# A change to a kernel

A Trainium2 kernel in raw Bass. Each change is traced through the code before it is run; then its result is given, and at the end why.

## The inputs

From the reference program:

~~~python
D_MODEL = 2048
BATCH = 1
SEQ = 256
DEPTH = 1
DEC_BATCH = 8
DEC_SEQ = 4
PAST_LEN = 2048
PAGE_SIZE = 128
N_BRANCH = 3
BRANCH_W = 3 * D_MODEL // 8
DK_A = 128
DV_A = 128
H_A = BRANCH_W // DV_A
CONV_W = 4
CHUNK_A = 64
DK_B = 64
DV_B = 128
H_B = BRANCH_W // DV_B
GLA_RANK = 16
GLA_NORMALIZER = 16.0
CHUNK_B = 16
N_C = 64
H_C = BRANCH_W // N_C
DECAY_LORA = 64
AAA_LORA = 64
GATE_LORA = 128
GN_EPS = 64e-5
D_FF = 5504
NORM_EPS = 1e-6
QKV_A = 2 * H_A * DK_A + H_A * DV_A
A_COLS = (QKV_A, H_A * DV_A, H_A, H_A)
B_COLS = (H_B * DK_B, H_B * DK_B, H_B * DV_B, H_B * DV_B, GLA_RANK)
C_COLS = (BRANCH_W, BRANCH_W, BRANCH_W, DECAY_LORA, AAA_LORA, GATE_LORA)
N_A = sum(A_COLS)
N_B = sum(B_COLS)
N_CC = sum(C_COLS)
N_GATE = N_BRANCH * D_MODEL
IN_COLS = (N_A, N_B, N_CC, N_GATE)
N_IN = sum(IN_COLS)
kernel_name = 'hybrid_gdn_gla_rwkv7_macaron_step'
~~~

The reference program's inputs, by name, type and shape:

~~~text
x_prompt: float32 [1, 256, 2048]
x_sample: float32 [8, 4, 2048]
state_gdn: float32 [1, 8, 6, 128, 128]
state_gdn_conv: float32 [1, 8, 3, 2304]
state_gla: float32 [1, 8, 6, 64, 128]
state_rwkv: float32 [1, 8, 12, 64, 64]
state_rwkv_shift: float32 [1, 8, 1, 2560]
w_in: float32 [1, 2048, 14108]
conv_a: float32 [1, 4, 2304]
a_log: float32 [1, 6]
dt_bias: float32 [1, 6]
gdn_norm: float32 [1, 128]
gla_gk_up: float32 [1, 16, 384]
gla_gk_bias: float32 [1, 384]
gla_norm: float32 [1, 128]
rwkv_mu: float32 [1, 2560]
rwkv_w0: float32 [1, 768]
rwkv_w_up: float32 [1, 64, 768]
rwkv_a0: float32 [1, 768]
rwkv_a_up: float32 [1, 64, 768]
rwkv_g_up: float32 [1, 128, 768]
rwkv_k_k: float32 [1, 768]
rwkv_k_a: float32 [1, 768]
rwkv_r_k: float32 [1, 768]
rwkv_ln_w: float32 [1, 768]
rwkv_ln_b: float32 [1, 768]
w_branch: float32 [1, 3, 768, 2048]
w_out: float32 [1, 2048, 2048]
norm_ff1: float32 [1, 2048]
w_ff1_up: float32 [1, 2048, 11008]
w_ff1_down: float32 [1, 5504, 2048]
norm_mix: float32 [1, 2048]
norm_ff2: float32 [1, 2048]
w_ff2_up: float32 [1, 2048, 11008]
w_ff2_down: float32 [1, 5504, 2048]
norm_final: float32 [2048]
~~~

## The kernel

This version passes the check below. Parts that the changes do not touch are left out, as marked.

~~~python
import math
from contextlib import ExitStack
import concourse.bass as bass
from concourse import mybir
F32 = mybir.dt.float32
F32R = mybir.dt.float32r
ALU = mybir.AluOpType
ACT = mybir.ActivationFunctionType
ADD, SUB, MUL = ALU.add, ALU.subtract, ALU.mult
P = 128
D = 2048
KD = D // P
TP, NSEQ, TS = 256, 8, 4
NT = TP + NSEQ * TS
# ... lines 15 to 17 left out
BW = 768
BT = BW // P
RANK, DLORA = 16, 64
# ... lines 21 to 25 left out
CP, CS = 32, TS
BLOCKS = ((0, 128, CP), (128, 128, CP), (256, 32, CS))
# ... lines 28 to 34 left out
R_FF1, R_MIX, R_FF2, R_FIN, R_MU, R_W0, R_A0, R_KK, R_KA, R_RK, R_LNW, R_LNB, R_GDN, R_GLA = (
    0, 16, 32, 48, 64, 84, 90, 96, 102, 108, 114, 120, 126, 127)
# ... lines 37 to 40 left out
        ph.append(dict(name=name, n=per_body, times=times, groups=groups))
    def ff(f):
        for h, tiles in enumerate(HALVES):
# ... lines 44 to 65 left out
PLAN = plan()
# ... lines 67 to 73 left out
def build(nc, i, o):
    ctx = ExitStack()
    with ctx:
        base = (nc.sbuf_base + 63) // 64 * 64
        class Map:
            def __init__(self, at, end):
                self.at, self.end = (at + 31) // 32 * 32, end
            def __call__(self, name, shape, dt=F32):
                t = nc.alloc_sbuf_tensor_at(name, shape, dt, offset=self.at)
                n = 4
                for s in shape[1:]:
                    n *= s
                self.at += (n + 31) // 32 * 32
                assert self.at <= self.end, (name, self.at, self.end)
                return t
        fixed = Map(base, nc.sbuf_usable_end)
        x = fixed("x", [P, KD, NT])
        xh = fixed("xh", [P, KD, NT], F32R)
        xl = fixed("xl", [P, KD, NT], F32R)
# ... lines 93 to 100 left out
        low = fixed("low", [P, 2, NT])
# ... lines 102 to 113 left out
        arena0 = fixed.at
        y_at = nc.sbuf_usable_end // 64 * 64 - 3 * BT * NT * 4
# ... lines 116 to 119 left out
        xrow = stage("xrow", [P, 3, D])
        prow = stage("prow", [P, 2, P])
# ... lines 122 to 128 stand in the diff
        merged = mmap("merged", [P, KD, NT])
        tmp = Map(hid.at, y_at)
        work = tmp("work", [P, 2, NT])
        prodt = tmp("prodt", [P, 2, NT])
# ... lines 133 to 139 stand in the diff
        ps = ctx.enter_context(nc.psum_tensor("ps", [P, 8, 512], F32))
        sems = {}
        def sem(name):
            if name not in sems:
                sems[name] = ctx.enter_context(nc.semaphore(name))
            return sems[name]
# ... lines 146 to 149 left out
        acc_empty = sem("acc_empty")
# ... lines 151 to 159 left out
        def source(name, s, it):
# ... lines 161 to 170 left out
            if name.startswith("in"):
                g = 8 if name.endswith("t") else 2 * it + s // 4
                c0 = {"A": 0, "B": COL_B, "C": COL_C}[name[2]]
                return w_in[:, k:k + 4, bass.ds(g * 256 + c0, 256)], 4
            if name == "out":
# ... lines 176 to 182 stand in the diff
            return it * p["per"][q] + (p["base"][q] + s // RING)
# ... lines 184 to 189 left out
        def turns(eng, p, body, unrolled=False):
# ... lines 191 to 193 left out
            else:
# ... lines 195 to 200 stand in the diff
            at = woven.get(engine, 0)
            woven[engine] = min(at + units, WOVEN_REST)
            return [divmod(u, 4) for u in range(at, woven[engine])]
        def sp_program(sp):
            for b, (t0, n, _) in enumerate(BLOCKS):
                src = i["x_prompt"][0][t0:t0 + n] if b < 2 else i["x_sample"].rearrange("b t d -> (b t) d")
                sp.dma_start(xrow[0:n, b, :], src).then_inc(sem("x_landed"), 16)
            for name in ORDER:
                p = PLAN[name]
                def body(it):
                    for s in range(p["n"]):
# ... lines 212 to 221 left out
                        else:
                            dst = raw[:, q, 0:kk * 256].rearrange("p (k n) -> p k n", k=kk)
                            parts = [(dst[:, a:b, :], src[:, a:b, :]) for a, b in ((kk // 2, kk), (0, kk // 2))]
                        sp.wait_ge(lo_ready[q], use(p, s, it) + 1)
                        for dst, src in parts:
# ... lines 227 to 243 stand in the diff
                pe.matmul(out, w, rh, start=start, stop=False)
                pe.matmul(out, w, rl, start=False, stop=False)
                return pe.matmul(out, wl, rh, start=False, stop=stop)
            def phase(name):
                p = PLAN[name]
                down, br = name.startswith("down"), name == "branch"
                pe.wait_ge(acc_empty, p["group0"])
                def body(it):
                    for s in range(p["n"]):
                        q = s % RING
                        pe.wait_ge(lo_ready[q], use(p, s, it) + 2)
                        if down:
                            for m in range(8):
                                g = it * 4 + (p["group0"] + m // 2)
                                if s == 0 and m % 2 == 0:
                                    pe.wait_ge(acc_empty, g - 3)
# ... lines 260 to 263 left out
                        size = 2 if br else 4
                        g, r = s // size, s % size
# ... lines 266 to 273 stand in the diff
                                               yh[:, y0 + k, :], yl[:, y0 + k, :],
# ... lines 275 to 283 left out
            def weave(units):
                for j, k in woven_units("pe", units):
                    name, it, s = WOVEN_SLOTS[j]
                    p, q, r = PLAN[name], s % RING, s % 4
                    if k == 0 and r == 0:
                        pe.wait_ge(acc_empty, p["group0"] + it * p["groups"] + s // 4)
                    if k == 0:
                        pe.wait_ge(lo_ready[q], use(p, s, it) + 2)
                    for c in range(2):
                        mm = three(ps[:, 6 + c, 0:NT], q, (2 * k + c) * P, xh[:, 4 * r + k, :],
                                   xl[:, 4 * r + k, :], r == 0 and k == 0, r == 3 and k == 3)
                    if k == 3:
# ... lines 296 to 311 stand in the diff
                if name == "inC":
                    pe_mixC(pe, weave)
                    pe_mixA(pe, weave)
# ... lines 315 to 328 stand in the diff
            f, h = int(name[4]), int(name[5])
# ... lines 330 to 348 left out
        def pe_norm(pe, n):
            for k in range(KD):
                pe.wait_ge(sem("sq_ready"), n * KD + k + 1)
                pe.matmul(ps[:, 7, 0:NT], ones[:, :], sq[:, k % 2, :], start=k == 0,
                          stop=k == KD - 1).then_inc(sem("sq_used"), 1)
        def act_program(act):
# ... lines 355 to 359 left out
            def phase(name):
                p = PLAN[name]
                size = {"up": 4, "do": p["n"], "br": 2}.get(name[0:2], 4)
                def body(it):
                    for s in range(p["n"]):
# ... lines 365 to 371 left out
                        if name.startswith("up"):
# ... lines 373 to 375 left out
                            act.wait_ge(acc_empty, G + 1)
                            m = HALVES[int(name[3])] - 1 if name.endswith("t") else it * 2 + g
                            act.activation(hidh[:, bass.ds(m, 1), :], prodt[:, 0:1, :],
                                           ACT.Copy).then_inc(hid_hi, 1)
                        if name == "branch" and g % 3 == 0:
# ... lines 381 to 386 stand in the diff
                    name, it, s = WOVEN_SLOTS[j]
                    p, q = PLAN[name], s % RING
                    if k == 0:
                        split(ahead(p, s, it))
                    if k < 3 or s % 4 < 3:
                        continue
                    g = it * p["groups"] + s // 4
                    G = p["group0"] + g
                    n = G - PLAN["inA"]["group0"]
                    act.wait_ge(multiplied[q], use(p, s, it) + 2)
                    if n:
                        act.wait_ge(sem("kept_stored"), 16 * n)
                    else:
                        act.wait_ge(sem("consts"), 2)
                    if name == "inA":
                        act.activation(kept[:, :, GAP:SEQW], ps[:, 6:8, 0:TP], ACT.Copy)
                        act.activation(kept[:, :, SEQW:PW].rearrange("p c (b t) -> p c b t", t=GAP + TS)[:, :, :, GAP:],
                                       ps[:, 6:8, TP:NT].rearrange("p c (b t) -> p c b t", t=TS),
                                       ACT.Copy).then_inc(acc_empty, 1)
                        dst, src = projA[:, 2 * g:2 * g + 2, :], kept[:, :, :]
                    else:
                        act.activation(kept[:, :, 0:NT], ps[:, 6:8, 0:NT], ACT.Copy).then_inc(acc_empty, 1)
                        m = n - GROUPS_A
                        dst = (projB[:, 2 * m:2 * m + 2, :] if name != "gate" else
                               gatesD[:, g // 8, g % 8 * 2 * NT:(g % 8 * 2 + 2) * NT].rearrange("p (c t) -> p c t", c=2))
                        src = kept[:, :, 0:NT]
                    act.wait_ge(acc_empty, G + 1)
                    act.dma_start(dst, src).then_inc(sem("kept_stored"), 16)
# ... lines 415 to 418 left out
            for name in ORDER:
                if name == "low":
# ... lines 421 to 429 stand in the diff
                    act_mixC(act, weave)
# ... lines 431 to 434 left out
        def act_split(act, src, dst, n, done):
            for k in range(n):
                act.activation(dst[:, k, :], src[:, k, :], ACT.Copy).then_inc(done, 1)
        def act_setup(act):
            pass
        def act_norm(act, n):
            groups = (2, PLAN["low"]["group0"], PLAN["up10"]["group0"],
                      PLAN[LAST]["group0"] + 8)[n]
            act.wait_ge(acc_empty, groups)
# ... lines 444 to 456 left out
        def dve_program(dve):
# ... lines 458 to 462 left out
            def phase(name):
                p = PLAN[name]
                size = {"up": 4, "do": p["n"], "br": 2}.get(name[0:2], 4)
                def body(it):
                    for s in range(p["n"]):
# ... lines 468 to 497 left out
                        elif name == "low":
                            dve.wait_ge(multiplied[q], use(p, s, it) + 2)
                            dve.tensor_copy(low[:, :, :], ps[:, 0:2, 0:NT]).then_inc(acc_empty, 1)
                        elif name.startswith("in"):
# ... lines 502 to 510 left out
                            cp.then_inc(acc_empty, 1)
                        elif name == "branch":
                            n, m = g % 3, (it * 2 + g // 3) * 2
                            dve.wait_ge(multiplied[q], use(p, s, it) + 2)
# ... lines 515 to 536 stand in the diff
                split((s, 0))
            dve_norm(dve, 0)
            for name in ORDER:
                if name == "low":
# ... lines 541 to 551 stand in the diff
                    dve_mixC(dve, weave)
                    dve_mixA(dve, weave)
# ... lines 554 to 565 stand in the diff
            dve.wait_ge(sem("par_turned"), 1)
            dve.tensor_copy(par1[:, :], ps[:, 0, 0:P]).then_inc(acc_empty, 1)
            dve.tensor_copy(par2[:, :], ps[:, 1, 0:75]).then_inc(acc_empty, 1)
# ... lines 569 to 575 left out
        def dve_norm(dve, n):
            dve.wait_ge(sem("sq_used"), KD * (n + 1))
# ... lines 578 to 588 left out
                    dve.wait_ge(sem("xn_ready"), n * KD + k - 1)
# ... lines 590 to 598 left out
                              SUB).then_inc(sem("xn_ready"), 1)
# ... lines 600 to 602 left out
            def link(self, ins):
                self.n += 1
                ins.then_inc(sem(self.name), 1)
                self.eng.wait_ge(sem(self.name), self.n)
            def mark(self, ins, step):
                self.done[step] = self.done.get(step, 0) + 1
                ins.then_inc(sem(step), 1)
                if self.name != "pe_chain":
                    self.eng.wait_ge(sem(step), self.done[step])
            def need(self, step, by=1):
                self.needed[step] = self.needed.get(step, 0) + by
                self.eng.wait_ge(sem(step), self.needed[step])
# ... lines 615 to 621 left out
        proj = Map(arena0, y_c)("proj", [P, 24, PW])
# ... lines 623 to 691 left out
        def bc(ap, axis, size):
            ap = ap.unsqueeze(axis)
# ... lines 694 to 700 stand in the diff
# ... lines 701 to 747 left out
        def dve_solve(dve, t, n, weave):
# ... lines 749 to 781 left out
# ... lines 782 to 790 stand in the diff
            pool.dma_start(wloraC[0:64, :], i["rwkv_w_up"][0]).then_inc(sem("lora_landed"), 16)
            pool.dma_start(wloraC[64:128, :], i["rwkv_a_up"][0]).then_inc(sem("lora_landed"), 16)
            pool.dma_start(srowC[0:8, :], i["state_rwkv_shift"][0].rearrange("b o n -> (b o) n")).then_inc(sem("lora_landed"), 16)
# ... lines 794 to 800 left out
            for g in range(2):
# ... lines 802 to 805 left out
                stored += 2
# ... lines 807 to 818 stand in the diff
                                   ts["so8"][64 * par:64 * par + 64, :, :]).then_inc(sem("out_stored"), 16)
                stored += 2
                pool.wait_ge(sem("out_stored"), 16 * stored)
# ... lines 822 to 826 left out
        def pe_mixC(pe, weave):
            e = on(pe, "pe_chain")
            pe.wait_ge(acc_empty, PLAN["inA"]["group0"])
# ... lines 830 to 855 left out
            for b in range(3):
                m, n, c, nch, t0, _ = kind(b)
# ... lines 858 to 863 stand in the diff
                            h = slice(64 * par, 64 * par + 64)
# ... lines 865 to 962 left out
# ... lines 963 to 969 stand in the diff
# ... lines 970 to 979 left out
        def cums(cs, p0, b, tiles=3):
# ... lines 981 to 984 left out
        def act_mixC(act, weave):
# ... lines 986 to 1008 left out
            for b in range(3):
                m, n, c, nch, t0, _ = kind(b)
                t = tC[b // 2]
                for g in range(2):
                    inc, exc, _, _, last = cums(csC, 3 * g, b)
# ... lines 1014 to 1025 stand in the diff
                    e.mark(cp, "C_tok_kept")
# ... lines 1027 to 1034 left out
                    else:
                        for p in range(3):
                            weave(U["s0t"])
# ... lines 1038 to 1046 stand in the diff
            e.mark(act.activation(sq_[:, :, :], sq_[:, :, :], ACT.Exp, scale=-0.5), "fin_rs")
        def dve_mixC(dve, weave):
            e = on(dve, "dve_chain")
            dve.wait_ge(acc_empty, PLAN["inA"]["group0"])
# ... lines 1051 to 1096 left out
            for b in range(3):
# ... lines 1098 to 1102 left out
                for g in range(2):
# ... lines 1104 to 1108 left out
                    e.link(dve.tensor_tensor(C("ai"), exc, mid, SUB))
# ... lines 1110 to 1112 left out
                    kk_, bb_ = kkC[:, p0:p0 + 3, t0:t0 + n], bbC[:, p0:p0 + 3, t0:t0 + n]
# ... lines 1114 to 1125 stand in the diff
                        mb = lambda k: bc(m[k][:, :], 1, 3)
# ... lines 1127 to 1183 left out
                            dve.nop().then_inc(sem("C_sd_used"), 1)
# ... lines 1185 to 1214 left out
            weave(U["fin"])
# ... lines 1216 to 1226 stand in the diff
                if p < 5:
# ... lines 1228 to 1237 left out
            dve.nop().then_inc(sem("mixer_done"), 1)
        startA = arena0 + 24 * PW * 4
        preA = Map(startA, y_a)
        rowsA = preA("rowsA", [27, 2304])
# ... lines 1242 to 1270 left out
        sqG = finA("sqG", [P, BT, NT])
# ... lines 1272 to 1281 stand in the diff
            pool.dma_start(o["conv_p"][0, 0], rowsA[0:3, :]).then_inc(sem("out_stored"), 16)
            pool.dma_start(o["conv_s"][0].rearrange("b j n -> (b j) n"), rowsA[3:27, :]).then_inc(sem("out_stored"), 16)
            stored += 2
            pool.wait_ge(sem("out_stored"), 16 * stored)
# ... lines 1286 to 1289 left out
            pool.wait_ge(sem("out_stored"), 16 * stored)
# ... lines 1291 to 1294 left out
        def sample_states(pool, e, stored, t, count, tag, src, dst):
# ... lines 1296 to 1299 left out
            for h in range(count):
                e.need("s_new")
                pool.dma_start(dst(h), t["s0", h % 2][:, :, :]).then_inc(sem("out_stored"), 16)
                stored += 1
                pool.wait_ge(sem("out_stored"), 16 * stored)
                if h + 2 < count:
                    load(h + 2)
            pool.nop().then_inc(sem("s_stored"), 1)
# ... lines 1308 to 1313 stand in the diff
            e.mark(mm, "A_hist")
            e.need("A_last")
            for m in range(18):
# ... lines 1317 to 1322 stand in the diff
# ... lines 1323 to 1326 left out
            for b in range(3):
# ... lines 1328 to 1373 left out
                else:
                    for h in range(6):
# ... lines 1376 to 1389 left out
                                           t["um"][:, 4 * k:4 * k + 4, :], start=True, stop=True)
# ... lines 1391 to 1397 stand in the diff
                mm = pe.matmul(ps[:, h, 0:NT], ones[:, :], sq_[:, h, :], start=True, stop=True)
# ... lines 1399 to 1404 stand in the diff
                e.need("A_conv")
                e.link(act.activation(proj[:, m, 0:TP], cvA[:, m % 2, 0:TP], ACT.Silu))
                e.mark(act.activation(proj[:, m, TP:NT].rearrange("p (b t) -> p b t", t=TS),
# ... lines 1408 to 1413 stand in the diff
                e.mark(act.activation(sqA[:, :, :], sqA[:, :, :], ACT.Exp, scale=-0.5), "fin_rs")
                weave(U["head"])
            for b in range(3):
# ... lines 1417 to 1436 left out
                else:
                    for h in range(6):
# ... lines 1439 to 1452 stand in the diff
                e.link(dve.tensor_copy(proj[:, m, SEQW:PW].rearrange("p (b t) -> p b t", t=7)[:, :, 0:GAP],
# ... lines 1454 to 1463 left out
            for m in range(18):
# ... lines 1465 to 1469 left out
                for j in (1, 2):
# ... lines 1471 to 1476 stand in the diff
            dve.wait_ge(sem("A_rows_stored"), 1)
# ... lines 1478 to 1491 left out
            for b in range(3):
# ... lines 1493 to 1512 left out
                e.link(dve.tensor_copy(R("gc"), ps[0:n, 1, 0:6]))
# ... lines 1514 to 1553 left out
                else:
                    for h in range(6):
# ... lines 1556 to 1566 left out
                        yy = ybuf[:, YA + h, t0:t0 + n]
# ... lines 1568 to 1580 stand in the diff
        startB = arena0 + 18 * PW * 4
        mapB = Map(startB, y_at)
# ... lines 1583 to 1589 stand in the diff
# ... lines 1590 to 1605 left out
        sqB = Map(startB, y_at)("sqB", [P, BT, NT])
        def pool_B(pool, e, stored):
            pool.wait_ge(sem("mixer_done"), 2)
# ... lines 1609 to 1615 stand in the diff
                               tB[0]["s"][64 * par:64 * par + 64, :, :]).then_inc(sem("out_stored"), 16)
            stored += 2
            pool.wait_ge(sem("out_stored"), 16 * stored)
# ... lines 1619 to 1622 left out
# ... lines 1623 to 1632 stand in the diff
# ... lines 1633 to 1660 left out
                else:
                    for p in range(3):
# ... lines 1663 to 1676 left out
# ... lines 1677 to 1689 stand in the diff
                inc, _, _, _, last = cums(csB, 0, b)
# ... lines 1691 to 1708 left out
                else:
                    for p in range(3):
                        e.need("B_ss_os")
                        for par in range(2):
# ... lines 1713 to 1730 stand in the diff
# ... lines 1731 to 1737 left out
            for b in range(3):
# ... lines 1739 to 1772 left out
                else:
                    for p in range(3):
# ... lines 1775 to 1786 left out
                        for par in range(2):
# ... lines 1788 to 1791 left out
                            else:
# ... lines 1793 to 1807 stand in the diff
# ... lines 1808 to 1888 left out
    arrays, ins, outs = {}, {}, {}
# ... lines 1890 to 1892 left out
        ins[name] = nc.dram_tensor(f"in_{name}", a.shape, mybir.dt.from_np(a.dtype), kind="ExternalInput").ap()
# ... lines 1894 to 1898 left out
~~~

## The check

Each version is built for the chip and then run in the instruction-level simulator with its race detector on. The run must end, and the outputs must be finite and agree with the reference within bounds. A version can fail by a data race, a semaphore race, a deadlock, NaN or inf, wrong values, a read of memory that it has not written, or a refusal by the build. The simulator fills memory that was never written with NaN and refuses most reads of bytes that still belong to an earlier tile.

## Change 1, to the kernel above

~~~diff
--- before.py
+++ after.py
@@ -122,7 +122,8 @@
         ymap = Map(y_at, nc.sbuf_usable_end)
         ybuf = ymap("ybuf", [P, 3 * BT, NT])
         YB, YA, YC = 0, BT, 2 * BT
-        ysp = Map(arena0, y_at)
+        BRANCHES, Y_OF = (0, 2, 1), (YA, YC, YB)
+        ysp = Map(y_at - 2 * 3 * BT * NT * 4, y_at)
         yh = ysp("yh", [P, 3 * BT, NT], F32R)
         yl = ysp("yl", [P, 3 * BT, NT], F32R)
         mmap = Map(y_at, nc.sbuf_usable_end)
@@ -133,7 +134,9 @@
         sq = tmp("sq", [P, 2, NT])
         rstd = tmp("rstd", [P, NT])
         normed = tmp("normed", [P, 2, NT])
-        gates = tmp("gates", [P, 2, 3, 2 * NT])
+        bmap = Map(arena0, ysp.at)
+        gates = bmap("gates", [P, 2, 3, 2 * NT])
+        gated = bmap("gatedY", [P, 2, NT])
         projA = nc.dram_tensor("projA", (P, 24, PW), F32, kind="Internal").ap()
         projB = nc.dram_tensor("projB", (P, 18, NT), F32, kind="Internal").ap()
         gatesD = nc.dram_tensor("gatesD", (P, 3, KD * NT), F32, kind="Internal").ap()
@@ -176,7 +179,7 @@
                 return w_out[:, k:k + 4, bass.ds((2 * it + s // 4) * 256, 256)], 4
             if name == "gate":
                 return w_in[:, k:k + 4, bass.ds((2 * it + s // 4) * 256 + COL_GATE, 256)], 4
-            pair, n, r = s // 6, s // 2 % 3, s % 2
+            pair, n, r = s // 6, BRANCHES[s // 2 % 3], s % 2
             return w_branch[:, n, 3 * r:3 * r + 3, bass.ds((2 * it + pair) * 256, 256)], 3
         def use(p, s, it):
             q = s % RING
@@ -195,6 +198,7 @@
                 with eng.Fori(0, p["times"]) as it:
                     body(it)
         LAST = ORDER[-1]
+        NORMED = ("up00", "low", "up10")
         WOVEN_REST = 4 * len(WOVEN_SLOTS)
         woven = {}
         def woven_units(engine, units):
@@ -227,17 +231,19 @@
                             sp.dma_start(dst, src).then_inc(landed[q], 16)
                         if name == "branch" and s % 6 == 1:
                             pair = s // 6
-                            sp.wait_ge(sem("mixer_done"), 2)
+                            sp.wait_ge(sem("B_whole"), 1)
                             sp.wait_ge(sem("kept_stored"), 16 * (GROUPS_A + GROUPS_B + GROUPS_G))
                             sp.wait_ge(acc_empty, it * 6 + (p["group0"] + 3 * pair - 3))
                             sp.dma_start(gates[:, pair, :, :],
                                          gatesD[:, :, bass.ds(it * (4 * NT) + 2 * pair * NT, 2 * NT)]).then_inc(sem("gates_landed"), 16)
                 turns(sp, p, body)
-            for b, (t0, n, _) in enumerate(BLOCKS):
-                dst = o["y_prompt"][0][t0:t0 + n] if b < 2 else o["y_sample"].rearrange("b t d -> (b t) d")
-                sp.wait_ge(sem("rows_out"), 4 * (b + 1))
-                sp.dma_start(dst, xrow[0:n, b, :]).then_inc(sem("stored"), 16)
-            sp.wait_ge(sem("stored"), 48)
+            for kq in range(4):
+                cols = slice(kq * 512, (kq + 1) * 512)
+                for b, (t0, n, _) in enumerate(BLOCKS):
+                    dst = o["y_prompt"][0][t0:t0 + n] if b < 2 else o["y_sample"].rearrange("b t d -> (b t) d")
+                    sp.wait_ge(sem("rows_out"), 3 * kq + b + 1)
+                    sp.dma_start(dst[:, cols], xrow[0:n, b, cols]).then_inc(sem("stored"), 16)
+            sp.wait_ge(sem("stored"), 12 * 16)
         def pe_program(pe):
             def three(out, q, col, rh, rl, start, stop):
                 w, wl = hi[:, q, col:col + P], lo[:, q, col:col + P]
@@ -266,8 +272,14 @@
                         G = it * p["groups"] + (p["group0"] + g)
                         if r == 0:
                             pe.wait_ge(acc_empty, G - 1)
+                        if s < 4 and name in NORMED:
+                            pe.wait_ge(sem("xn_ready"), KD * NORMED.index(name) + 4 * (s + 1))
+                        if name == "out" and s < 4:
+                            pe.wait_ge(sem("merged_ready"), 2 * s + 2)
                         if br:
-                            y0 = (YA, YB, YC)[g % 3] + 3 * r
+                            y0 = Y_OF[g % 3] + 3 * r
+                            if s < 6:
+                                pe.wait_ge(sem("y_ready"), 3 * (s + 1))
                             for k in range(3):
                                 for c in range(2):
                                     mm = three(ps[:, g % 2 * 2 + c, 0:NT], q, (2 * k + c) * P,
@@ -296,16 +308,10 @@
                         mm.then_inc(multiplied[q], 1)
             pe_setup(pe)
             for name in ORDER:
-                if name in ("up00", "low", "up10"):
-                    n = ("up00", "low", "up10").index(name)
-                    pe_norm(pe, n)
-                    pe.wait_ge(sem("xn_ready"), KD * (n + 1))
-                if name == "out":
-                    pe.wait_ge(sem("merged_ready"), KD)
+                if name in NORMED:
+                    pe_norm(pe, NORMED.index(name))
                 if name in WOVEN:
                     continue
-                if name == "branch":
-                    pe.wait_ge(sem("mixer_done"), 3)
                 if name.startswith("down"):
                     pe.wait_ge(hid_lo, hidden_before(name))
                 phase(name)
@@ -315,14 +321,14 @@
                     pe_mixB(pe, weave)
                     weave(WOVEN_REST)
             pe_norm(pe, 3)
-            for b, (t0, n, _) in enumerate(BLOCKS):
-                for kq in range(4):
-                    r = 4 * b + kq
+            for kq in range(4):
+                for b, (t0, n, _) in enumerate(BLOCKS):
+                    r = 3 * kq + b
                     pe.wait_ge(sem("final_ready"), 4 * (kq + 1))
                     if r >= 4:
                         pe.wait_ge(sem("rows_out"), r - 3)
                     for k in range(4):
-                        mm = pe.transpose(ps[0:n, 4 + r % 4, k * P:(k + 1) * P],
+                        mm = pe.transpose(ps[0:n, r % 4, k * P:(k + 1) * P],
                                           x[:, 4 * kq + k, t0:t0 + n], ident[:, :])
                     mm.then_inc(sem("final_turned"), 1)
         def hidden_before(name):
@@ -381,6 +387,10 @@
                             act.wait_ge(sem("gates_landed"), it * 32 + 16 * (g // 3 + 1))
                             gg = gates[:, g // 3, :, :]
                             act.activation(gg, gg, ACT.Sigmoid).then_inc(gate_ready, 1)
+                        if name == "branch" and g % 3 == 2:
+                            act.wait_ge(sem("gated"), it * 4 + 2 * (g // 3 + 1))
+                            pair = bass.ds((it * 2 + g // 3) * 2, 2)
+                            act.activation(xh[:, pair, :], merged[:, pair, :], ACT.Copy).then_inc(sem("merged_hi"), 1)
                 turns(act, p, body, name == LAST)
             def weave(units):
                 for j, k in woven_units("act", units):
@@ -421,9 +431,6 @@
                     act_norm(act, 1)
                 if name == "up10":
                     act_norm(act, 2)
-                if name == "out":
-                    act.wait_ge(sem("gated"), 2 * KD // 2)
-                    act_split(act, merged, xh, KD, sem("merged_hi"))
                 if name not in WOVEN:
                     phase(name)
                 if name == "inC":
@@ -515,22 +522,27 @@
                             if n == 0:
                                 dve.wait_ge(gate_ready, it * 2 + (FT + g // 3 + 1))
                             br = ps[:, g % 2 * 2:g % 2 * 2 + 2, 0:NT]
-                            gg = gates[:, g // 3, n, :].rearrange("p (c t) -> p c t", c=2)
+                            gg = gates[:, g // 3, BRANCHES[n], :].rearrange("p (c t) -> p c t", c=2)
                             if n == 0:
                                 dve.tensor_tensor(merged[:, bass.ds(m, 2), :], gg, br,
                                                   MUL).then_inc(acc_empty, 1)
                             else:
-                                dve.tensor_tensor(prodt[:, :, :], gg, br,
+                                dve.tensor_tensor(gated[:, :, :], gg, br,
                                                   MUL).then_inc(acc_empty, 1)
                                 dve.wait_ge(acc_empty, G + 1)
                                 mm = merged[:, bass.ds(m, 2), :]
-                                dve.tensor_tensor(mm, mm, prodt[:, :, :], ADD).then_inc(sem("gated"), 1)
+                                dve.tensor_tensor(mm, mm, gated[:, :, :], ADD).then_inc(sem("gated"), 1)
                                 dve.wait_ge(sem("gated"), it * 4 + (2 * (g // 3) + n))
+                            if n == 2:
+                                dve.wait_ge(sem("merged_hi"), it * 2 + (g // 3 + 1))
+                                pair = bass.ds(m, 2)
+                                dve.tensor_tensor(xl[:, pair, :], merged[:, pair, :], xh[:, pair, :].bitcast(F32),
+                                                  SUB).then_inc(sem("merged_ready"), 1)
                 turns(dve, p, body, name == LAST)
             def weave(units):
                 for j, k in woven_units("dve", units):
                     name, it, s = WOVEN_SLOTS[j]
-                    if k == 0:
+                    if k == 3:
                         split(ahead(PLAN[name], s, it))
             dve_setup(dve)
             for s in range(AHEAD):
@@ -541,11 +553,6 @@
                     dve_norm(dve, 1)
                 if name == "up10":
                     dve_norm(dve, 2)
-                if name == "out":
-                    for k in range(KD):
-                        dve.wait_ge(sem("merged_hi"), k + 1)
-                        dve.tensor_tensor(xl[:, k, :], merged[:, k, :], xh[:, k, :].bitcast(F32),
-                                          SUB).then_inc(sem("merged_ready"), 1)
                 if name not in WOVEN:
                     phase(name)
                 if name == "inC":
@@ -554,12 +561,12 @@
                     dve_mixB(dve, weave)
                     weave(WOVEN_REST)
             dve_norm(dve, 3)
-            for b, (t0, n, _) in enumerate(BLOCKS):
-                for kq in range(4):
-                    r = 4 * b + kq
+            for kq in range(4):
+                for b, (t0, n, _) in enumerate(BLOCKS):
+                    r = 3 * kq + b
                     dve.wait_ge(sem("final_turned"), r + 1)
                     dve.tensor_copy(xrow[0:n, b, kq * 512:(kq + 1) * 512],
-                                    ps[0:n, 4 + r % 4, :]).then_inc(sem("rows_out"), 1)
+                                    ps[0:n, r % 4, :]).then_inc(sem("rows_out"), 1)
         def dve_setup(dve):
             for q in range(RING):
                 dve.nop().then_inc(lo_ready[q], 1)
@@ -694,7 +701,7 @@
             shape = list(ap.shape)
             shape[axis] = size
             return ap.to_broadcast(shape)
-        SOLVE = {P: (4, 3, 3, 3, 3, 2, 2), 32: (1, 1, 1)}
+        SOLVE = {P: (2, 3, 3, 3, 2, 2, 2), 32: (1, 1, 1)}
         def pe_solve(pe, t, n, weave):
             e = on(pe, "pe_chain")
             units = iter(SOLVE[n])
@@ -782,9 +789,9 @@
             e.need("so_ex")
             e.mark(dve.tensor_tensor(T("tt"), region(2, n, n), T("tt"), ADD), "so_ex_kept")
             weave(next(units))
-        U = dict(shift=60, lora=4, kk=6, prod=8, tok=4, wz=2, z=1, scz=0, sco=3, s0t=1, ssz=1, sso=3,
-                 s8t=1, fin=4, conv=3, head=8, gc=4, aprod=6, az=4, ascz=1, asco=4, assz=0, asso=3,
-                 bprod=4, bsco=2, bsso=4)
+        U = dict(start=8, feat=6, hist=16, shift=80, lora=4, kk=6, prod=8, tok=2, wz=2, z=1, scz=0, sco=2, s0t=1, ssz=1, sso=3,
+                 s8t=1, fin=4, conv=4, head=8, gc=4, aprod=6, az=4, ascz=1, asco=4, assz=0, asso=3,
+                 bgk=14, fin2=12, hn=12, afin=8, bfin=10, bprod=4, bsco=2, bsso=4)
         def pool_mixers(pool):
             e = on(pool, "pool_chain2")
             pool.wait_ge(acc_empty, PLAN["inA"]["group0"])
@@ -807,12 +814,15 @@
                 pool.wait_ge(sem("out_stored"), 16 * stored)
                 pool.nop().then_inc(sem("C_states_stored"), 1)
             e.need("C_sd_clear")
-            for p in range(BT):
-                if p:
-                    e.need("C_sd_used")
+            def load_sd(p):
                 for par in range(2):
                     pool.dma_start(ts["sd"][64 * par:64 * par + 64, :, 64 * par:64 * par + 64],
                                    i["state_rwkv"][0, :, 2 * p + par].rearrange("b v k -> v b k")).then_inc(sem("C_sd"), 16)
+            load_sd(0)
+            for p in range(BT):
+                e.need("C_sd_used")
+                if p < BT - 1:
+                    load_sd(p + 1)
                 e.need("C_so8")
                 for par in range(2):
                     pool.dma_start(o["rwkv_s"][0, :, 2 * p + par].rearrange("b v k -> v b k"),
@@ -858,6 +868,7 @@
                 t = tC[b // 2]
                 for g in range(2):
                     p0 = 3 * g
+                    weave(U["feat"])
                     e.need("feat")
                     for r, (l, rh) in enumerate((("ai", "bi"), ("ki", "ai"), ("bi", "ri"))):
                         for par in range(2):
@@ -963,7 +974,7 @@
             for p in range(BT):
                 mm = pe.matmul(ps[:, p, 0:NT], ones64[:, :], sqF[:, p, :], start=True, stop=True)
             e.mark(mm, "hn_sum")
-            weave(U["fin"])
+            weave(U["fin2"])
             e.need("hn_sq")
             for p in range(BT):
                 mm = pe.matmul(ps[:, p, 0:NT], ones64[:, :], sqF[:, p, :], start=True, stop=True)
@@ -1014,12 +1025,12 @@
                     e.need("diff")
                     act.activation(t["ri"][:, :, :], t["dm"][:, :, :], ACT.Exp)
                     act.activation(t["ki"][:, :, :], t["dm"][:, :, :], ACT.Exp, scale=-1.0)
-                    act.activation(t["ai"][:, :, :], t["ai"][:, :, :], ACT.Exp)
+                    e.mark(act.activation(t["ai"][:, :, :], t["ai"][:, :, :], ACT.Exp), "C_exps")
                     act.activation(t["kl"][:, :, :], t["kl"][:, :, :], ACT.Exp)
                     act.activation(chunks(t["rr"][:, :, :], c), inc, ACT.Exp)
                     act.activation(chunks(t["aa"][:, :, :], c), exc, ACT.Exp)
                     e.mark(act.activation(t["pl"][:, :, 0:nch], last, ACT.Exp), "C_exps")
-                    weave(U["prod"])
+                    weave(U["feat"] + U["prod"])
                     e.need("C_tok")
                     for k, dst in enumerate(("klT", "blT", "aT", "vT")):
                         cp = act.activation(t[dst][0:n, :, :], ps[0:n, 2 + k, 0:3 * P].rearrange("p (h t) -> p h t", t=P), ACT.Copy)
@@ -1038,9 +1049,9 @@
                             e.need("ss_z")
                             e.mark(act.activation(ybuf[:, YC + 3 * g + p, t0:t0 + n], ps[:, 3, 0:32], ACT.Copy), "ss_o_kept")
                             weave(U["ssz"] + U["sso"] + U["s8t"])
-            weave(2 * U["fin"])
+            weave(U["fin"])
             act_norm_tail(e, act, "C", sqF)
-            weave(2 * U["fin"])
+            weave(U["fin2"] + 2 * U["fin"])
         def act_norm_tail(e, act, tag, sq_):
             e.need("fin_eps")
             e.link(act.activation(sq_[:, :, :], sq_[:, :, :], ACT.Ln))
@@ -1114,12 +1125,13 @@
                     e.link(dve.tensor_tensor(A("ri"), r_, A("ri"), MUL))
                     e.link(dve.tensor_tensor(A("bi"), bb_, A("ki"), MUL))
                     e.link(dve.tensor_tensor(A("ki"), k_, A("ki"), MUL))
-                    e.link(dve.scalar_tensor_tensor(A("ai"), kk_, -1.0, A("ai"), MUL, MUL))
+                    e.mark(dve.scalar_tensor_tensor(A("ai"), kk_, -1.0, A("ai"), MUL, MUL), "feat")
+                    e.need("C_exps")
                     e.link(dve.tensor_tensor(A("bl"), bb_, A("kl"), MUL))
                     e.link(dve.tensor_tensor(A("kl"), k_, A("kl"), MUL))
                     e.link(dve.tensor_tensor(A("rr"), r_, A("rr"), MUL))
-                    e.mark(dve.scalar_tensor_tensor(A("aa"), kk_, -1.0, A("aa"), MUL, MUL), "feat")
-                    weave(U["prod"])
+                    e.link(dve.scalar_tensor_tensor(A("aa"), kk_, -1.0, A("aa"), MUL, MUL))
+                    weave(U["feat"] + U["prod"])
                     e.need("C_prod")
                     for par in range(2):
                         q = slice(3 * par, 3 * par + 3)
@@ -1216,11 +1228,11 @@
             e.need("hn_sum")
             e.link(dve.scalar_tensor_tensor(Y, PS6, -1.0 / 64, Y, MUL, ADD))
             e.mark(dve.tensor_tensor(sqF[:, :, :], Y, Y, MUL), "hn_sq")
-            weave(U["fin"])
             e.need("hn_sum")
             e.mark(dve.tensor_scalar(sqF[:, :, :], PS6, 1.0 / 64, GN_EPS, MUL, ADD), "fin_eps")
             e.need("fin_rs")
             e.link(dve.tensor_tensor(Y, Y, sqF[:, :, :], MUL))
+            weave(U["fin2"])
             for p in range(BT):
                 e.link(dve.tensor_scalar(Y[:, p, :], Y[:, p, :], par1[:, R_LNW + p:R_LNW + p + 1], par1[:, R_LNB + p:R_LNB + p + 1], MUL, ADD))
                 ins = dve.scalar_tensor_tensor(sqF[:, p, :], proj[:, p, 0:NT], par1[:, R_RK + p:R_RK + p + 1], proj[:, 6 + p, 0:NT], MUL, MUL)
@@ -1272,10 +1284,11 @@
         zgG = finA("zgG", [P, BT, NT])
         def pool_A(pool, e, stored):
             pool.wait_ge(sem("mixer_done"), 1)
+            pool.dma_start(rowsA[0:24, :], i["state_gdn_conv"][0].rearrange("b j n -> (b j) n")).then_inc(sem("a_landed"), 16)
             pool.wait_ge(sem("kept_stored"), 16 * GROUPS_A)
             for k in range(4):
                 pool.dma_start(proj[:, 6 * k:6 * k + 6, :], projA[:, 6 * k:6 * k + 6, :]).then_inc(sem("projA_landed"), 16)
-            pool.dma_start(rowsA[0:24, :], i["state_gdn_conv"][0].rearrange("b j n -> (b j) n")).then_inc(sem("a_landed"), 16)
+            pool.dma_start(gkupB[:, :], i["gla_gk_up"][0]).then_inc(sem("gk_landed"), 16)
             for k, name in ((0, "a_log"), (1, "dt_bias")):
                 pool.dma_start(smA[:, k, :], i[name][0].partition_broadcast(P)).then_inc(sem("a_landed"), 16)
             e.need("A_rows")
@@ -1308,6 +1321,7 @@
             return stored
         def pe_mixA(pe, weave):
             e = on(pe, "pe_chain")
+            weave(U["hist"])
             pe.wait_ge(sem("a_landed"), 48)
             for m in range(18):
                 mm = pe.transpose(ps[:, 0, 24 * m:24 * m + 24], rowsA[0:24, m * P:(m + 1) * P], ident[0:24, 0:24])
@@ -1317,6 +1331,7 @@
                 mm = pe.transpose(ps[0:27, 1 + m // 4, m % 4 * P:m % 4 * P + P], lastA[:, m, :], ident[:, :])
             e.mark(mm, "A_last_turned")
             weave(18 * U["conv"])
+            weave(U["hn"])
             for half in range(2):
                 e.need("hn_sq")
                 for h in range(6):
@@ -1391,7 +1406,9 @@
                         e.mark(mm, "ss_os")
                         weave(U["asso"])
                         e.need("ss_s_kept")
+            weave(U["afin"])
             pe_head_norm(e, pe, "A", sqG)
+            weave(U["afin"])
         def pe_head_norm(e, pe, tag, sq_):
             e.need("hn_sq")
             for h in range(6):
@@ -1399,6 +1416,7 @@
             e.mark(mm, "hn_sum")
         def act_mixA(act, weave):
             e = on(act, "act_chain")
+            weave(U["hist"])
             act.wait_ge(sem("a_landed"), 48)
             e.link(act.activation(smA[:, 0, :], smA[:, 0, :], ACT.Exp))
             for m in range(18):
@@ -1408,6 +1426,7 @@
                                       cvA[:, m % 2, SEQW:PW].rearrange("p (b t) -> p b t", t=7)[:, :, 0:TS],
                                       ACT.Silu), "A_silu")
                 weave(U["conv"])
+            weave(U["hn"])
             for half in range(2):
                 e.need("fin_eps")
                 e.link(act.activation(sqA[:, :, :], sqA[:, :, :], ACT.Ln))
@@ -1439,14 +1458,17 @@
                         e.need("ss_z")
                         e.mark(act.activation(ybuf[:, YA + h, t0:t0 + n], ps[:, 3, 0:32], ACT.Copy), "ss_o_kept")
                         weave(U["assz"] + U["asso"])
+            weave(U["afin"])
             e.need("A_fin")
             e.link(act.activation(zgG[:, :, 0:TP], proj[:, 18:24, GAP:SEQW], ACT.Silu))
             for h in range(6):
                 e.link(act.activation(zgG[:, h, TP:NT].rearrange("p (b t) -> p b t", t=TS),
                                       proj[:, 18 + h, SEQW:PW].rearrange("p (b t) -> p b t", t=7)[:, :, GAP:], ACT.Silu))
             act_norm_tail(e, act, "A", sqG)
+            weave(U["afin"])
         def dve_mixA(dve, weave):
             e = on(dve, "dve_chain")
+            weave(U["hist"])
             e.need("A_hist")
             dve.wait_ge(sem("projA_landed"), 64)
             for m in range(18):
@@ -1471,6 +1493,7 @@
                     e.link(dve.scalar_tensor_tensor(cv, proj[:, m, j:j + W], tap(j), cv, MUL, ADD))
                 e.mark(dve.scalar_tensor_tensor(cv, proj[:, m, 3:3 + W], tap(3), cv, MUL, ADD), "A_conv")
                 weave(U["conv"])
+            weave(U["hn"])
             e.need("A_silu", 2)
             e.need("A_last_turned")
             e.mark(dve.tensor_copy(rowsA[0:27, :], psf[0:27, 512:512 + 2304]), "A_rows")
@@ -1568,13 +1591,17 @@
                         e.mark(dve.tensor_tensor(yy, ps[:, 5, 0:32], yy, ADD), "ss_s_kept")
             dve.wait_ge(sem("s_stored"), 1)
             dve.nop().then_inc(sem("A_fin"), 1)
+            weave(U["afin"])
             dve_head_norm(e, dve, "A", sqG, zgG[:, :, :], YA, R_GDN)
+            weave(U["afin"])
             dve.nop().then_inc(sem("mixer_done"), 1)
-        def dve_head_norm(e, dve, tag, sq_, gate, y0, gain):
+        def dve_head_norm(e, dve, tag, sq_, gate, y0, gain, meanwhile=None):
             Y = ybuf[:, y0:y0 + 6, :]
             e.mark(dve.tensor_tensor(sq_[:, :, :], Y, Y, MUL), "hn_sq")
             e.need("hn_sum")
             e.mark(dve.tensor_scalar(sq_[:, :, :], ps[:, 0:6, 0:NT], 1.0 / P, EPS, MUL, ADD), "fin_eps")
+            if meanwhile:
+                meanwhile(0, 2 * BT)
             e.need("fin_rs")
             e.link(dve.scalar_tensor_tensor(Y, Y, par1[:, gain:gain + 1], sq_[:, :, :], MUL, MUL))
             e.link(dve.tensor_tensor(Y, Y, gate, MUL))
@@ -1583,7 +1610,7 @@
         csB = mapB("csB", [P, 3, CW])
         startB = mapB.at
         preB = Map(startB, y_at)
-        gkupB = preB("gkupB", [RANK, 384])
+        gkupB = Map(y_at - 2048, y_at)("gkupB", [RANK, 384])
         gxB = preB("gxB", [P, 3, NT])
         glB = preB("glB", [P, 3, NT])
         padB = preB("padB", [P, CW])
@@ -1609,7 +1636,6 @@
             pool.wait_ge(sem("kept_stored"), 16 * (GROUPS_A + GROUPS_B))
             for k in range(3):
                 pool.dma_start(proj[:, 6 * k:6 * k + 6, 0:NT], projB[:, 6 * k:6 * k + 6, :]).then_inc(sem("projB_landed"), 16)
-            pool.dma_start(gkupB[:, :], i["gla_gk_up"][0]).then_inc(sem("gk_landed"), 16)
             e.need("state_whole")
             for par in range(2):
                 pool.dma_start(o["gla_p"][0, 0].rearrange("(p r) k v -> r k p v", r=2)[par],
@@ -1623,10 +1649,11 @@
         def pe_mixB(pe, weave):
             e = on(pe, "pe_chain")
             pe.wait_ge(sem("gk_landed"), 16)
+            pe.wait_ge(sem("mixer_done"), 2)
             for p in range(3):
                 mm = pe.matmul(ps[:, p, 0:NT], gkupB[:, p * P:(p + 1) * P], low[0:RANK, 1, :], start=True, stop=True)
             e.mark(mm, "B_gk")
-            weave(U["gc"])
+            weave(U["bgk"])
             e.need("B_gx")
             for b in range(3):
                 m, n, c, nch, t0, _ = kind(b)
@@ -1677,13 +1704,15 @@
                         e.mark(mm, "B_ss_os")
                         weave(U["bsso"])
                         e.need("ss_s_kept")
+            weave(U["bfin"])
             pe_head_norm(e, pe, "B", sqB)
+            weave(U["bfin"])
         def act_mixB(act, weave):
             e = on(act, "act_chain")
             e.need("B_gx")
             e.link(act.activation(glB[:, :, :], glB[:, :, :], ACT.Exp, scale=-1.0))
             e.mark(act.activation(glB[:, :, :], glB[:, :, :], ACT.Ln, bias=ones[:, 0:1]), "B_gl")
-            weave(U["gc"])
+            weave(U["bgk"])
             for b in range(3):
                 m, n, c, nch, t0, _ = kind(b)
                 t = tB[b // 2]
@@ -1713,18 +1742,25 @@
                             ins = act.activation(ybuf[:, YB + 2 * p + par, t0:t0 + n], ps[:, par, 0:32], ACT.Copy)
                         e.mark(ins, "B_ss_o")
                         weave(U["bsso"])
+            weave(U["bfin"])
             e.need("B_fin")
             e.link(act.activation(proj[:, 12:18, 0:NT], proj[:, 12:18, 0:NT], ACT.Silu))
+            split_y(act, Y_ORDER[0:2 * BT])
             act_norm_tail(e, act, "B", sqB)
+            weave(U["bfin"])
             act.wait_ge(sem("B_whole"), 1)
-            act_split(act, ybuf, yh, 3 * BT, sem("y_hi"))
+            split_y(act, Y_ORDER[2 * BT:])
+        Y_ORDER = [y + k for y in Y_OF for k in range(BT)]
+        def split_y(act, tiles):
+            for k in tiles:
+                act.activation(yh[:, k, :], ybuf[:, k, :], ACT.Copy).then_inc(sem("y_hi"), 1)
         def dve_mixB(dve, weave):
             e = on(dve, "dve_chain")
             e.need("B_gk")
             for p in range(3):
                 e.link(dve.tensor_scalar(gxB[:, p, :], ps[:, p, 0:NT], par2[:, R_BIAS + p:R_BIAS + p + 1], None, ADD))
             e.mark(dve.scalar_tensor_tensor(glB[:, :, :], gxB[:, :, :], -1.0, gxB[:, :, :], MUL, ALU.max), "B_gx")
-            weave(U["gc"])
+            weave(U["bgk"])
             e.need("B_gl")
             e.link(dve.scalar_tensor_tensor(gxB[:, :, :], gxB[:, :, :], 0.0, glB[:, :, :], ALU.min, SUB))
             e.link(dve.memset(padB[:, :], 0.0))
@@ -1793,15 +1829,16 @@
                                 e.link(ins)
             dve.wait_ge(sem("s_stored"), 2)
             dve.nop().then_inc(sem("B_fin"), 1)
-            dve_head_norm(e, dve, "B", sqB, proj[:, 12:18, 0:NT], YB, R_GLA)
+            weave(U["bfin"])
+            def rest(k0, k1):
+                for k in range(k0, k1):
+                    y = Y_ORDER[k]
+                    dve.wait_ge(sem("y_hi"), k + 1)
+                    dve.tensor_tensor(yl[:, y, :], ybuf[:, y, :], yh[:, y, :].bitcast(F32), SUB).then_inc(sem("y_ready"), 1)
+            dve_head_norm(e, dve, "B", sqB, proj[:, 12:18, 0:NT], YB, R_GLA, rest)
+            weave(U["bfin"])
             dve.nop().then_inc(sem("B_whole"), 1)
-            for k in range(3 * BT):
-                dve.wait_ge(sem("y_hi"), k + 1)
-                ins = dve.tensor_tensor(yl[:, k, :], ybuf[:, k, :], yh[:, k, :].bitcast(F32), SUB)
-                if k < 3 * BT - 1:
-                    e.link(ins)
-                else:
-                    ins.then_inc(sem("mixer_done"), 1)
+            rest(2 * BT, 3 * BT)
         vectors = [("norm_ff1", R_FF1, 16), ("norm_mix", R_MIX, 16), ("norm_ff2", R_FF2, 16),
                    ("norm_final", R_FIN, 16), ("rwkv_mu", R_MU, 20), ("rwkv_w0", R_W0, 6),
                    ("rwkv_a0", R_A0, 6), ("rwkv_k_k", R_KK, 6), ("rwkv_k_a", R_KA, 6),
~~~

### Trace

1. Hunks in order.
- Maps: `ysp` moves to the 41472 bytes below `y_at`. `gates` and new `gated` go to `Map(arena0, ysp.at)`.
- Branch order becomes (0, 2, 1) with `Y_OF` = (YA, YC, YB).
- SP: the gates load waits on `B_whole`; 12 quarter-row stores count `rows_out`.
- PE: per-slot waits on `xn_ready`, `merged_ready` and `y_ready`; final transposes use banks 0-3.
- ACT and DVE: the `merged` split moves into the branch phase (`merged_hi`, `merged_ready`). The DVE woven split moves to k == 3.
- `SOLVE` and `U` counts change, with new weaves.
- Pool: `load_sd` runs ahead.
- Mixer C: `C_exps` is marked twice and `feat` earlier.
- Mixer A: `rowsA` and `gkupB` load earlier.
- Mixer B: PE waits on `mixer_done`; y is split in two parts and the third `mixer_done` increment goes away.

2. Space. With NT = 256 + 32 = 288, `gates` takes 2·3·576·4 = 13824 bytes and `gated` 2304, ending at arena0 + 16128. yh and yl take 20736 each, which is exactly the 41472 reserved. The new map must leave 16128 bytes, and the `ysp` assertion is met exactly. `gkupB` needs 384·4 = 1536 of its 2048. No refusal appears.

3. Does `gates` overwrite live data? Together with `gated` it covers `proj` from its start into the tile-12 area. `proj[:, 12:18]` is read by the gate multiply in `dve_head_norm`. SP now has `sp.wait_ge(sem("B_whole"), 1)`, and the `B_whole` nop follows that linked multiply. `gated` is written by DVE in the branch phase, later still. Closed.

4. Do the early yh and yl writes hit B's buffers? ACT's first `split_y` comes after `e.need("B_fin")`. DVE gives that after `s_stored` 2, so the tile work and the pool's state stores have ended. The ones still in use beside it are `proj[:, 12:18]` and, above that, `sqB`. It starts near arena0 + 18·315·4 + csB; PW = 315 and CW near 304 are inferred, giving an end near arena0 + 33.2 KB. yh starts at `y_at` - 41472, but the arena's width is in left-out lines. The old `tmp` map held `hid` plus about 24 KB below `y_at`, which suggests about 75 KB and a fit. It cannot be proved.

5. y counts. `Y_ORDER` is tiles 6..11, 12..17, 0..5. PE at s = 0 waits for 3 and reads tiles 6..8; at s = 1 it waits for 6 and reads 9..11. At s = 2 it waits for 9 and reads YC's first three; at s = 5 it waits for 18 and reads YB's last three. Weights use n = BRANCHES[s//2%3] = 0, 2, 1 and the gates use the same table. Values agree.

6. `merged` shares bytes with `ybuf`: tiles 0,1 of one are YB's first tiles of the other. ACT's reads are over, since DVE waits up to `y_hi` 18 before its branch phase. DVE's own reads (k = 12, 13) precede its write in DVE program order, with four more `rest` subtractions between. No semaphore states this for the first pair, because PE has then seen only `y_ready` 6. It is a write after a read on one engine. The Trainium skill's VectorE page says the queue is strict FIFO and that an unheld instruction may start early; its staleness warning is for a read after a write. The write also waits on `multiplied` and `gate_ready`, and the gates DMA behind the latter follows `B_whole`. A small risk stays open.

7. `merged` split. For it = 0, g = 2: `gated` reaches 2, ACT waits for 2 and copies to xh giving `merged_hi` 1; DVE waits for 1, writes xl and gives `merged_ready` 1. Next pair: 4, 2, 2. Eight pairs give 8. PE in `out` waits 2s+2 = 2, 4, 6, 8 and reads four tiles per slot. The last readers of the old xh were the woven gate matmuls, which ACT itself waited for before evacuating them. Closed.

8. Norm waits. For `low`, s = 0 waits 16 + 4 = 20 and s = 3 waits 32. Bank 7 is read into the rstd computation before any normed tile exists. Later phases on the same xh follow those waits. Closed.

9. Mixer C. DVE's existing `A` work reads ri, ki and ai; the first `C_exps` mark sits on the ai activation, after ri and ki. The second need covers kl, rr, aa and pl. Can PE transpose kl or aa before DVE has scaled them, now that `feat` is early? The products after `e.need("feat")` use ai, bi, ki, ri. They make 18 blocks of 128 columns, three in each of banks 0-5, while the transposes fill banks 2-5. PE should therefore wait for DVE's copies after `C_prod`, and those follow the aa link. The exact wait is left out, so this is strong inference.

10. `load_sd`. Old needs of `C_sd_used` were 5, new are 6. The DVE nop stands at the indentation of the `for p` body in the sample branch, so it runs 2·3 = 6 times. Load p+1 is issued after use p, so one load pair is in flight. Closed.

11. C's tail. Does PE's `weave(U["fin2"])`, 12 units, stand before something DVE needs first? The `hn_sum` before it comes from sqF matmuls, so it is the variance sum; the later one is the r·k bonus sum. DVE needs the variance, marks `fin_eps`, needs `fin_rs`, weaves `fin2`, then makes the bonus. ACT weaves `fin2` after its tail. The three streams match and no cycle forms.

12. Other weaves. `feat`: PE weaves 6 before its need, but DVE's `feat` needs only ACT's exps, which precede ACT's 14. `hist`, `hn`, `afin`, `bgk` and `bfin` stand at matching points. inA must be whole by `projA_landed`: shift +20, feat +36, tail +8 and hist +16 outweigh tok -12, sco about -16 and solve -12. Closed as far as printed lines go.

13. Does waiting for `B_whole` at branch slot 1 starve ACT's split ahead? Slot 1's weights are sent before that wait. The old code waited there for every `kept_stored`, which needs ACT past the last woven slot, so AHEAD cannot exceed 2 and slot 2 is not demanded. With the k == 3 split, PE slot j needs DVE's unit 4j-5, an allowance of about five units. Visible blocking points stay within it.

14. Remaining `mixer_done` waits are 1 and 2, matching two increments. `a_landed` still totals 48. `rowsA` still waits for `mixer_done` 1. `gk_landed` is 16 and `gkupB` is written once. Can mixer A's tiles reach `y_at` - 2048 after the load? `y_a` and those tiles are left out, so this stays open.

15. Final rows. r = 3kq + b runs 0..11; PE waits r-3 before reusing bank r%4, DVE counts r+1, and SP waits 3kq+b+1. Twelve stores give 192. Banks 0-3 were evacuated before norm 3. Closed.

16. No certain fault appears. The riskiest access is the early yh/yl write, closed by `e.need("B_fin")` except for its unseen distance from `sqB`. `gkupB` under mixer A and the `merged` write after read follow. The forecast is a pass, with a data race as the main alternative.

Verdict before the run: it passes the check (chance of passing: 69 in 100).

### Result

The version failed with a data race.

~~~text
RaceCondition: Single-core race (core 0)
WRITE(merged_82) without proper synchronization with prior op READ(ybuf_79) which is DVE instruction #1541, but this WRITE is only synchronized with DVE instructions through #1540.
Prior Instruction I-8614 : DVE TensorTensor wait:S[y_hi]>=13 out=[dt.float32r@yl_81_set:[[5184, 128], [1, 288]]] in=[dt.float32@ybuf_79_set:[[5184, 128], [1, 288]], dt.float32@yh_80_set:[[5184, 128], [1, 288]]] op=AluOpType.subtract  update:S[y_ready]++1
Current Instruction I-8646 : DVE TensorTensor out=[dt.float32@merged_82_set:R[DVE_tmp_8653][[4608, 128], [1, 576]]] in=[dt.float32@gates_88_set:[[3456, 128], [1, 576]], dt.float32@ps_set:[[4096, 128], [512, 2], [1, 288]]] op=AluOpType.mult  update:S[acc_empty]++1
~~~

## Trying a fix

Step 6 found this fault. The prior READ(ybuf_79), I-8614 with y_hi>=13, is the k = 12 subtraction on tile 0; the current WRITE(merged_82), I-8646, covers it. DVE must await its own y_ready 18, once after the last rest, which also covers k = 13 and all later pairs.

~~~diff
--- before.py
+++ after.py
@@ -1840,4 +1840,5 @@
             dve.nop().then_inc(sem("B_whole"), 1)
             rest(2 * BT, 3 * BT)
+            dve.wait_ge(sem("y_ready"), 3 * BT)
         vectors = [("norm_ff1", R_FF1, 16), ("norm_mix", R_MIX, 16), ("norm_ff2", R_FF2, 16),
                    ("norm_final", R_FIN, 16), ("rwkv_mu", R_MU, 20), ("rwkv_w0", R_W0, 6),
~~~

The two rest calls give 12 + 6 = 18 increments of y_ready, so the wait counts every read of ybuf by DVE before the first write to merged. ACT gives all 18 y_hi without waiting for the branch phase, so no cycle forms. What remains is a second fault behind the first, in the branch, out or final phases, whose counts agree on the printed lines. Chance of passing: 83 in 100.

The patched version passed the check.

The run confirms that the check accepts this order, the race detector included; the patched version was not run on a chip. The wait cures the fault, since it counts all 18 subtractions. It gives up no hunk of the change, only the freedom of DVE to go on before the last subtraction completes. The same wait before the `n == 0` multiply would also serve. No hunk was tested alone.

## Why change 1 failed

The race message gives the deciding rule: DVE program order alone is not synchronization, so a wait or an explicit drain must cover the read before DVE writes the same bytes. Before the change `e.link(ins)` covered the first 17 subtractions, and PE awaited the last one's `mixer_done` at 3 before its matmuls.

A chip is likely unharmed (not run): the Trainium skill's PSUM page, not the VectorE page that step 6 names, calls the VectorE queue strict FIFO, and the hazard measured on the VectorE page is read after write.

The trace in hindsight. Step 6 found the pair and the gap, then discounted it: "No semaphore states this for the first pair", followed by "A small risk stays open". It let the strict FIFO stand in for a semaphore, although the check includes a race detector and the printed code links same-engine accesses in many places. The removed lines `e.link(ins)` and `ins.then_inc(sem("mixer_done"), 1)` showed what had ordered these reads. Step 14 counted `mixer_done` waits 1 and 2 as matching, but never asked what PE's removed `pe.wait_ge(sem("mixer_done"), 3)` had ordered.

Step 6 was right that only the first pair is exposed: at g = 2 PE's slot 5 waits for `y_ready` 18, and DVE waits on `multiplied` for it before reaching tiles 2 and 3. Step 16 then ranked this pair last, behind the early yh/yl write and `gkupB`, which were open only for distance. The patched version leaves both placements as they were, and it passes.

To carry over. When a change drops links or a final completion wait, and a later instruction of the same VectorE overwrites an aliased buffer that those instructions read, name the semaphore value that covers the last read of the overwritten bytes. VectorE queue order does not satisfy this race detector, even where a chip would probably be safe.
